# A change to a kernel

A Trainium2 kernel in raw Bass. Each change is traced through the code before it is run; then its result is given, and at the end why.

## The inputs

From the reference program:

~~~python
D_MODEL = 1024
BATCH = 1
SEQ = 256
DEPTH = 2
DEC_BATCH = 8
DEC_SEQ = 4
PAST_LEN = 2048
PAGE_SIZE = 128
N_EVEN = (DEPTH + 1) // 2
N_ODD = DEPTH // 2
CHUNK = 128
EPS = 1e-6
A_HEADS = 4
A_DK = 128
A_DV = 256
A_WIDTH = A_HEADS * A_DV
B_HEADS = 16
B_HEADDIM = 64
B_WIDTH = B_HEADS * B_HEADDIM
B_GROUPS = 2
B_STATE = 128
B_CONV = 4
B_CONV_DIM = B_WIDTH + 2 * B_GROUPS * B_STATE
C_HEADS = 8
C_DK = 128
C_DV = 256
C_WIDTH = C_HEADS * C_DV
ROPE_BASE = 10000.0
D_FF = 2816
FFN_CONV = 3
A_IN = 2 * A_HEADS * A_DK + A_WIDTH + 2 * A_HEADS + A_WIDTH
B_IN = B_WIDTH + B_CONV_DIM + B_HEADS
EVEN_IN = A_IN + B_IN
EVEN_MIX = A_WIDTH + B_WIDTH
ODD_IN = 2 * C_HEADS * C_DK + 2 * C_WIDTH
kernel_name = 'mlstm_ssd_retention_convffn_hybrid_step'
~~~

The reference program's inputs, by name, type and shape:

~~~text
x_prompt: float32 [1, 256, 1024]
x_sample: float32 [8, 4, 1024]
state_mlstm_C: float32 [1, 8, 4, 128, 256]
state_mlstm_n: float32 [1, 8, 4, 128]
state_mlstm_m: float32 [1, 8, 4]
state_ssd_conv: float32 [1, 8, 3, 1536]
state_ssd_h: float32 [1, 8, 16, 64, 128]
state_ret_S: float32 [1, 8, 8, 128, 256]
state_ffn_conv: float32 [2, 8, 2, 5632]
norm_mix_g: float32 [2, 1024]
norm_ffn_g: float32 [2, 1024]
norm_final_g: float32 [1024]
even_w_in: float32 [1, 1024, 5656]
mlstm_igate_b: float32 [1, 4]
mlstm_fgate_b: float32 [1, 4]
mlstm_norm_g: float32 [1, 1024]
ssd_conv_w: float32 [1, 4, 1536]
ssd_conv_b: float32 [1, 1536]
ssd_dt_bias: float32 [1, 16]
ssd_A_log: float32 [1, 16]
ssd_D: float32 [1, 16]
ssd_norm_g: float32 [1, 1024]
even_w_out: float32 [1, 2048, 1024]
odd_w_in: float32 [1, 1024, 6144]
ret_norm_g: float32 [1, 2048]
odd_w_out: float32 [1, 2048, 1024]
ffn_w_up: float32 [2, 1024, 5632]
ffn_conv_w: float32 [2, 3, 5632]
ffn_conv_b: float32 [2, 5632]
ffn_w_down: float32 [2, 2816, 1024]
~~~

## The kernel

This version passes the check below. Parts that the changes do not touch are left out, as marked.

~~~python
import math
from contextlib import ExitStack
import numpy as np
import concourse.bass as bass
from concourse import mybir
F32 = mybir.dt.float32
F32R = mybir.dt.float32r
ALU = mybir.AluOpType
ACT = mybir.ActivationFunctionType
P = 128
D = 1024
KD = D // P
TP, NB, TS = 256, 8, 4
NS = NB * TS
T = TP + NS
EPS = 1e-6
AH, AV = 4, 256
CH, CV = 8, 256
BH, BP, BG = 16, 64, 2
HG = BH // BG
GW = HG * BP
KSCALE = P ** -0.5
FF = 2816
KF = FF // P
XB = 12
W1, W2 = 3, 2
# ... lines 27 to 32 stand in the diff
LOG_GAMMA = [math.log1p(-2.0 ** (-5.0 - h)) for h in range(CH)]
EVEN = [("q", i) for i in range(AH)] + [("k", i) for i in range(AH)] + [("v", i) for i in range(8)] \
    + [("gates", 0)] + [("og", i) for i in range(8)] + [("z", i) for i in range(8)] \
    + [("xbc", i) for i in range(XB)]
ODD = [("rq", i) for i in range(CH)] + [("rk", i) for i in range(CH)] + [("rv", i) for i in range(16)] \
    + [("rg", i) for i in range(16)]
UP = [("up", i) for i in range(2 * KF)]
OUT = [("out", i) for i in range(KD)]
PHASES = [("even", EVEN, KD), ("even_out", OUT, 16), ("up0", UP, KD), ("down0", OUT, KF),
          ("odd", ODD, KD), ("odd_out", OUT, 16), ("up1", UP, KD), ("down1", OUT, KF)]
def plan_tiles():
    tiles, start, at = [], {}, 0
    for phase, kinds, k in PHASES:
        start[phase] = len(tiles)
        for n, (kind, i) in enumerate(kinds):
            first = at + n * k
            if k == 2 * CHUNK:
                first = at + (n // 4) * 4 * k + (n % 4) * CHUNK
# ... lines 51 to 54 left out
TILES, START, CHUNKS = plan_tiles()
BY_DVE = ("gates", "out", "rq", "rk")
def place(t, k):
    K, first = TILES[t][3:]
# ... lines 59 to 63 left out
def parts():
    t = 0
    while t < len(TILES):
        K = TILES[t][3]
# ... lines 68 to 80 left out
JOBS = []
def _jobs():
    def job(name, by):
# ... lines 84 to 90 stand in the diff
            job("abc1", "act")
        front(kind, 0)
        for h in range(n):
            if kind == "a" and h + 2 < n:
                job(f"abc{h + 2}", "act")
            job(f"{kind}o0{h}", "act")
            job(f"{kind}o1{h}", "act")
# ... lines 98 to 109 stand in the diff
    def turned_back(kind, h):
        for i in range(2):
            job(f"{kind}yt{2 * h + i}", "dve")
    job("norm0", "act")
    for i in range(8):
        job(f"v{i}", "dve")
    for name in ("col0", "col1", "adec", "sdec"):
        job(name, "dve")
    heads("a", AH, [f"xn{i}" for i in range(8)])
    for g in range(BG):
        job(f"bn{g}", "act")
    for g in range(BG):
        job(f"cb{g}", "dve")
    job("sbc0", "act")
    job("sbc1", "act")
# ... lines 125 to 131 stand in the diff
            job(f"su0.{h - SU0}", "dve")
    job("si1", "dve")
    job("sp0", "act")
    job("sp1", "act")
    for b in range(NB):
        job(f"su1.{b}", "dve")
    for i in range(8):
        job(f"sy{i}", "dve")
    for g in range(BG):
        job(f"sn{g}", "act")
    job("norm1", "act")
# ... lines 143 to 157 left out
CONST_W = _at
# ... lines 159 to 165 left out
VEC_W = _at
# ... lines 167 to 176 left out
def build(nc, xin, wts, consts, starts, vecs, sconv, fconv, c_in, r_in, h_in,
          y_out, c_out, cp_out, m_out, sconv_out, h_out, hp_out, r_out, rp_out, f_out):
    ctx = ExitStack()
    with ctx:
# ... lines 181 to 193 left out
        xT = keep.take("xT", [P, KD, T])
        hH = keep.take("hH", [P, KD, T], F32R)
        hL = keep.take("hL", [P, KD, T], F32R)
        hF = keep.take("hF", [P, KD, T])
# ... lines 198 to 200 left out
        cst = keep.take("cst", [P, CONST_W])
        vec = keep.take("vec", [P, VEC_W])
# ... lines 203 to 219 left out
        kg = att.take("kg", [P, 2, 2, P])
        kgm = att.take("kgm", [P, NB, P], F32R)
        at_num = att.at
        num = att.take("num", [P, 2, 3, AV + 1])
# ... lines 224 to 227 left out
        kgs = att.take("kgs", [P, P])
        kst = att.take("kst", [P, P], F32R)
        vst = att.take("vst", [P, AV + 2], F32R)
        stats = att.take("stats", [P, 3, 6])
        mv = att.take("mv", [P, 3, 2])
        sm = att.take("sm", [P, 8, 3])
# ... lines 234 to 244 left out
        even = Area(max(ml.at, y2.at))
        xbcT = even.take("xbcT", [P, XB, T])
        zT = even.take("zT", [P, 8, T])
        cols = even.take("cols", [P, 3, 2 * P])
# ... lines 249 to 282 left out
        yn = sd.take("yn", [P, 3, D])
# ... lines 284 to 293 left out
        def const(name):
            at, w = CONSTS[name]
            return cst[:, at:at + w]
# ... lines 297 to 302 left out
        bank = [ctx.enter_context(nc.psum_tensor(f"gemm{i}", [P, 512], F32)) for i in range(4)]
        mixb = [ctx.enter_context(nc.psum_tensor(f"mix{i}", [P, 512], F32)) for i in range(4)]
        def mb(name):
            return mixb[JOB[name] % 4]
        def sem(name):
            return ctx.enter_context(nc.semaphore(name))
        resets_in, kgm_ready, cm_ready = sem("resets_in"), sem("kgm_ready"), sem("cm_ready")
        x_in = [sem(f"x_in{i}") for i in range(2)]
        const_in, table_in, vec_in = sem("const_in"), sem("table_in"), sem("vec_in")
# ... lines 312 to 318 left out
        pst_out, fout_out, small_out, y_stored = (sem(n) for n in ("pst_out", "fout_out", "small_out", "y_stored"))
        act_step, dve_step, pool_step = sem("act_step"), sem("dve_step"), sem("pool_step")
        hi_ready, lo_ready, mid_read = sem("hi_ready"), sem("lo_ready"), sem("mid_read")
        gemm_done, mix_done = sem("gemm_done"), sem("mix_done")
        gemm_act, gemm_dve = sem("gemm_act"), sem("gemm_dve")
        mix_act, mix_dve = sem("mix_act"), sem("mix_dve")
# ... lines 325 to 330 left out
        var_ready, inv_ready, yn_ready = sem("var_ready"), sem("inv_ready"), sem("yn_ready")
        yhi_ready, ylo_ready = sem("yhi_ready"), sem("ylo_ready")
        xws_ready, exp2_ready, e_ready, xw_ready = (sem(n) for n in ("xws_ready", "exp2_ready", "e_ready", "xw_ready"))
        dec_ready, ynat_ready, bm_ready = sem("dec_ready"), sem("ynat_ready"), sem("bm_ready")
        zq_ready, sq2_ready, srs_ready, yg_ready = (sem(n) for n in ("zq_ready", "sq2_ready", "srs_ready", "yg_ready"))
        rope_ready, y_ready = sem("rope_ready"), sem("y_ready")
        ROW = [slice(i * NS, (i + 1) * NS) for i in range(3)]
        STACK = slice(0, 3 * NS)
        kst_hi, klo_ready = sem("kst_hi"), sem("klo_ready")
        vst_hi, vst_ready = sem("vst_hi"), sem("vst_ready")
        xt_ready, xst_hi, bst_hi = sem("xt_ready"), sem("xst_hi"), sem("bst_hi")
        class Steps:
            def __init__(self, eng, own_sem):
                self.eng, self.own, self.count, self.last = eng, own_sem, {}, None
            def do(self, ins, s=None):
                s = self.own if s is None else s
                self.count[s.name] = self.count.get(s.name, 0) + 1
                ins.then_inc(s, 1)
                self.last = (s, self.count[s.name])
            def settle(self):
                self.eng.wait_ge(*self.last)
# ... lines 352 to 355 left out
        def wait_job(eng, name):
            eng.wait_ge(mix_done, JOB[name] + 1)
        def wait_empty(eng, name):
            n = JOB[name]
            eng.wait_ge(mix_act if JOBS[n][1] == "act" else mix_dve, JOB_EMPTIED[n])
# ... lines 361 to 369 left out
            a = ap.unsqueeze(axis)
            return a.broadcast_to([*a.shape[:axis], n, *a.shape[axis + 1:]])
        YA = ((hH, hL), (YH, YL))
# ... lines 373 to 380 stand in the diff
            kind, h, _ = HEADS[hg]
            t = (c_out if out else c_in) if kind == "a" else (r_out if out else r_in)
            w = AV + 1 if kind == "a" else CV
            return t[h][:, 4 * x:4 * x + 4, :], w
        def state(n):
            return (st_a if HEADS[n // 2][0] == "a" else st_r)[n % SLOTS]
# ... lines 387 to 397 stand in the diff
                    c = at[0]
                    if c >= RING:
                        sp.wait_ge(lo_ready, c - RING + 1)
                    sp.dma_start(raw[:, c % RING, :], wts[c]).then_inc(raw_in[c % RING], 16)
                    at[0] += 1
            def load(n):
                if n >= SLOTS:
                    sp.wait_ge(st_out[n % SLOTS], 16 * (n // SLOTS))
                src, w = state_dram(n, False)
                sp.dma_start(state(n)[:, :, 0:w], src).then_inc(st_in[n % SLOTS], 16)
            def heads(kind, count, first, w):
                for h in range(count):
                    hg = first + h
                    wait_empty(sp, f"{kind}sp{h}")
                    sp.dma_start(cp_out[h] if kind == "a" else rp_out[h], pout[:, hg % 2, 0:w]).then_inc(pout_out[hg % 2], 16)
                    for x in range(2):
                        n = 2 * hg + x
                        wait_empty(sp, f"{kind}ss{h}.{4 * x + 3}")
                        dst, _ = state_dram(n, True)
                        sp.dma_start(dst, state(n)[:, :, 0:w]).then_inc(st_out[n % SLOTS], 16)
                    for n in range(2 * hg + SLOTS - 1, 2 * hg + SLOTS + 1):
                        if 2 * first + SLOTS <= n < 2 * (first + count):
                            load(n)
# ... lines 421 to 426 stand in the diff
            stream(16)
            for n in range(3):
                load(n)
            stream(E_OUT + 2 * RING)
            sp.wait_ge(silu_done, XB)
            sp.wait_ge(tail_done, XB)
# ... lines 433 to 435 left out
            sp.wait_ge(ylo_ready, 8)
            for i in range(SLOTS):
                sp.wait_ge(st_out[i], 16 * len(range(i, 2 * AH, SLOTS)))
            for i in range(2):
                sp.wait_ge(pout_out[i], 16 * (AH // 2))
            for n in range(SSLOTS):
                load_ssd(n)
            for n in range(BG * NB):
                g, b = divmod(n, NB)
                if n == NB:
                    for i in range(BG):
                        wait_empty(sp, f"sp{i}")
                        sp.dma_start(hp_out[:, i * GW:(i + 1) * GW], pst[:, i, :]).then_inc(pst_out, 16)
                wait_empty(sp, f"su{g}.{b}")
                sp.dma_start(h_out[b][:, g * GW:(g + 1) * GW], sts[n % SSLOTS]).then_inc(sts_out[n % SSLOTS], 16)
                m = n + SSLOTS - 2
                if SSLOTS <= m < BG * NB:
                    sp.wait_ge(sts_out[m % SSLOTS], 16)
                    load_ssd(m)
                if n == NB - 1:
                    for m in range(n + SSLOTS - 1, BG * NB):
                        sp.wait_ge(sts_out[m % SSLOTS], 16)
                        load_ssd(m)
            stream(R_IN + 16)
            for n in range(2 * AH, 2 * AH + SLOTS):
                load(n)
# ... lines 462 to 470 stand in the diff
            def tiles(ts, rhs, operand=None, k0=0, k1=None):
                K = TILES[ts[0]][3]
                k1 = K if k1 is None else k1
                for t in ts:
                    if t >= 4 and k0 == 0:
                        wait_tile_empty(pe, t - 4)
                for k in range(k0, k1):
                    if operand is not None:
                        pe.wait_ge(operand[0], operand[1] + k + 1)
                    for t in ts:
# ... lines 481 to 489 left out
                        last = mm(out, lo, xh, start=False, stop=(k == K - 1))
                        if k == K - 1:
                            last.then_inc(gemm_done, 1)
                        elif pos == CHUNK - 1:
                            last.then_inc(mid_read, 1)
# ... lines 495 to 502 left out
            def free_bank(name):
                n = JOB[name]
                assert n == turn_of[0], name
                turn_of[0] += 1
                if n >= 4:
                    wait_empty(pe, JOBS[n - 4][0])
                return mb(name)
            def norm(n):
                out = free_bank(f"norm{n}")[:, 0:T]
                for i in range(KD):
                    pe.wait_ge(sq_ready, KD * n + i + 1)
                    last = mm(out, ones, hF[:, i, :], start=(i == 0), stop=(i == KD - 1))
                last.then_inc(mix_done, 1)
            def normed(k):
                return hH[:, k, :], hL[:, k, :]
            def turn(name, src):
                out = free_bank(name)
                for g, (a, n) in enumerate(((0, P), (P, P), (TP, NS))):
                    last = nc.tensor.transpose(out[0:n, g * P:(g + 1) * P], src[:, a:a + n], ident)
                last.then_inc(mix_done, 1)
            def turn_back(name, src):
                out = free_bank(name)
                for g, (a, n) in enumerate(((0, P), (P, P), (TP, NS))):
                    last = nc.tensor.transpose(out[:, a:a + n], src(g)[0:n], ident[0:n, 0:n])
                last.then_inc(mix_done, 1)
# ... lines 528 to 531 left out
            def log_rows(name, rows, n, h):
                out = free_bank(name)
                one = ident[0:n, h:h + 1].broadcast_to([n, P])
                mm(out[:, 0:BLK], identR[:], drop[:], start=True, stop=False)
                mm(out[:, 0:TP], one, rows[0:n, 0:TP], start=False, stop=False)
                mm(out[:, TP:BLK], one, rows[0:n, P:T], start=False, stop=True).then_inc(mix_done, 1)
            def row_max(h):
                log_rows(f"abc{h}", nM, AH, h)
            def front(kind, h, qk):
                q, k = qk(h)
                if kind == "r":
                    pe.wait_ge(rope_ready, CH + h + 1)
                out = free_bank(f"{kind}sc{h}")
                scores(out, k, q).then_inc(mix_done, 1)
# ... lines 546 to 558 stand in the diff
                    ahead()
                out = free_bank(f"{kind}oi{h}")
                pe.wait_ge(qm_ready, hg + 1)
                for b in range(NB):
                    n = 2 * hg + b // 4
                    pe.wait_ge(st_in[n % SLOTS], 16 * (n // SLOTS + 1))
                    last = mm(out[0:NS, 0:w], qTm[:, hg % 2, b, :], state(n)[:, b % 4, 0:w],
                              start=(b == 0), stop=(b == NB - 1))
# ... lines 567 to 580 stand in the diff
                    turn_back(f"{kind}yt{2 * h + i}", lambda g: num[:, hg % 2, g, i * P:(i + 1) * P])
            def heads(kind, n, first, qk, va, w):
                for h in range(n):
                    if kind == "a" and h + 2 < n:
                        row_max(h + 2)
                    middle(kind, h, first + h, lambda g: va(g, h), w, (lambda: front(kind, h + 1, qk)) if h + 1 < n else None)
            def ffn(l):
                norm(2 * l + 1)
                t0 = START[f"up{l}"]
                tiles([t0, t0 + 1], normed, (xlo_ready, KD * (2 * l + 1)))
# ... lines 591 to 597 left out
            def gate_columns():
# ... lines 599 to 602 left out
                for h in range(AH):
                    last = mm(out[:, h * NB:(h + 1) * NB], ident[0:AH, h:h + 1].broadcast_to([AH, P]),
                              rsm[0:AH, 2, 0:NB], start=True, stop=True)
                last.then_inc(mix_done, 1)
                out = free_bank("sdec")
                mm(out[:, 0:NB * BH], ones[0:BH, :], dg[0:BH, :, :].rearrange("p b h -> p (b h)"),
                   start=True, stop=True).then_inc(mix_done, 1)
            pe.wait_ge(const_in, 16)
# ... lines 611 to 631 left out
            for g in range(BG):
                out = free_bank(f"cb{g}")
                scores(out, xbcT[:, 8 + g, :], xbcT[:, 10 + g, :]).then_inc(mix_done, 1)
            def say(h):
# ... lines 636 to 642 left out
                mm(out[0:NS, 2 * BP:3 * BP], e[0:NS, TP + P:BLK], x[0:NS, 2, :], start=True, stop=True)\
                    .then_inc(mix_done, 1)
# ... lines 645 to 648 left out
            def si(g):
                out = free_bank(f"si{g}")
                pe.wait_ge(cm_ready, 1)
                for b in range(NB):
                    n = g * NB + b
                    pe.wait_ge(sts_in[n % SSLOTS], 16 * (n // SSLOTS + 1))
                    last = mm(out[0:NS, :], cm[:, g, b, :], sts[n % SSLOTS], start=(b == 0), stop=(b == NB - 1))
                last.then_inc(mix_done, 1)
            def sp_(g):
                sl = slice(g * GW, (g + 1) * GW)
                out = free_bank(f"sp{g}")
                mm(out[:, :], bnat[:, 0, g, :], xdt[:, 0, sl], start=True, stop=False)
                mm(out[:, :], bnat[:, 1, g, :], xdt[:, 1, sl], start=False, stop=True).then_inc(mix_done, 1)
            def su(g, b):
                sl = slice(g * GW, (g + 1) * GW)
                out = free_bank(f"su{g}.{b}")
                mm(out[:, :], bm[STACK, b, g, :], xws[STACK, sl], start=True, stop=True).then_inc(mix_done, 1)
# ... lines 666 to 687 left out
            for g in range(BG):
                out = free_bank(f"sn{g}")
                for i in range(4):
                    pe.wait_ge(sq2_ready, 4 * g + i + 1)
                    last = mm(out[:, 0:T], ones, xbcT[:, 4 * g + i, :], start=(i == 0), stop=(i == 3))
                last.then_inc(mix_done, 1)
# ... lines 694 to 714 left out
        def _(eng):
# ... lines 716 to 718 left out
            def split(upto):
                while at[0] <= min(upto, CHUNKS - 1):
                    c = at[0]
                    eng.wait_ge(raw_in[c % RING], 16 * (c // RING + 1))
                    if c >= RING:
                        wait_read(eng, c - RING)
                    s.do(act(wh[:, c % RING, :], raw[:, c % RING, :], ACT.Copy), hi_ready)
                    at[0] += 1
# ... lines 727 to 730 left out
            eps = vec[:, VEC_W - 1:VEC_W]
            def log_and_exp():
                nc.scalar.preload_act_table_set("natural_log_exp_and_others")
            def norm(n):
                log_and_exp()
                if n:
                    eng.wait_ge(xlo_ready, KD * n)
# ... lines 738 to 742 left out
                for i in range(KD):
                    if n:
                        eng.wait_ge(x_ready, KD * (n - 1) + i + 1)
                    elif i % (KD // 2) == 0:
# ... lines 747 to 753 stand in the diff
                s.settle()
                s.do(act(rstd[:], rstd[:], ACT.Exp, scale=-0.5), rstd_ready)
                if n == 4:
                    return
                for i in range(KD):
                    eng.wait_ge(h_ready, KD * n + i + 1)
                    s.do(act(hH[:, i, :], hF[:, i, :], ACT.Copy), xhi_ready)
            def y_high(n, dst, src):
                s.do(act(dst, src, ACT.Copy), yhi_ready)
            def weights(kind, h, hg):
                sl = hg % 2
                if h >= 2:
                    wait_empty(eng, f"{kind}sc{h - 2}")
                if kind == "a":
                    wait_job(eng, f"abc{h}")
                    b = mb(f"abc{h}")
                    s.do(act(E[:, sl, 0:TP], b[:, 0:TP], ACT.Exp, bias=cols[:, 0, h:h + 1]))
                    s.do(act(E[:, sl, TP:TP + P], b[:, TP:TP + P], ACT.Exp, bias=cols[:, 1, h:h + 1]))
                    s.do(act(E[0:NS, sl, TP + P:BLK], b[0:NS, TP + P:BLK], ACT.Exp, bias=cols[0:NS, 2, h:h + 1]), mix_act)
                else:
                    s.do(act(E[:, sl, :], dist, ACT.Exp, scale=LOG_GAMMA[h]), exp_ready)
            def back(kind, h, Y):
                for i in range(2):
# ... lines 777 to 798 stand in the diff
                        wait_job(eng, f"{kind}o{g}{h}")
                        s.do(act(num[:, hg % 2, g, 0:w], mb(f"{kind}o{g}{h}")[:, 0:w], ACT.Copy), mix_act)
                    if hg >= 2:
# ... lines 802 to 808 stand in the diff
                    if hg == 0:
                        silu_x(XB - 2)
# ... lines 811 to 822 stand in the diff
                t0 = START[f"up{l}"]
                eng.wait_ge(zeroed, 4 + 2 * l)
                def silu(j):
# ... lines 826 to 829 left out
                def high(j):
                    eng.wait_ge(hid_ready, KF * l + j + 1)
                    s.do(act(HH[:, j, :], hidF[:, j % 3, :], ACT.Copy), hidhi_ready)
# ... lines 833 to 862 left out
            for t in range(T0, START["even_out"]):
# ... lines 864 to 892 left out
                elif kind == "og":
                    if i == 0:
                        eng.wait_ge(xlo_ready, KD)
# ... lines 896 to 898 left out
                elif kind == "xbc":
# ... lines 900 to 903 left out
                    s.do(act(p[:, W1:W1 + TP], b[:, 0:TP], ACT.Copy))
                    s.do(act(padded(p, W1)[:, :, W1:], smp(b), ACT.Copy), gemm_act)
                    if i >= 2:
                        silu_x(i - 2)
                if t == FRONT - 1:
                    log_and_exp()
# ... lines 910 to 915 stand in the diff
            for g in range(BG):
                wait_job(eng, f"bn{g}")
                b = mb(f"bn{g}")
                s.do(act(bnat[:, 0:2, g, :], b[:, 0:TP].rearrange("p (g n) -> p g n", g=2), ACT.Copy))
                s.do(act(bst[ROW[0], g, :], b[0:NS, TP:TP + P], ACT.Copy), bst_hi)
                s.do(act(bst[ROW[2], g, :], b[0:NS, TP:TP + P], ACT.Copy), bst_hi)
                s.do(act(bnat[0:NS, 2, g, :], b[0:NS, TP:TP + P], ACT.Copy), mix_act)
# ... lines 923 to 928 stand in the diff
                    wait_job(eng, f"say{h - 3}")
                b, x = mb(f"sbc{h}"), E2[:, h % 3, :]
                c = P + h
# ... lines 932 to 937 stand in the diff
            log_and_exp()
            for i in range(8):
                eng.wait_ge(zq_ready, i + 1)
                s.do(act(xbcT[:, i, :], zT[:, i, :], ACT.Square), sq2_ready)
            for g in range(BG):
                wait_job(eng, f"sn{g}")
                s.do(act(rst2[:, g, :], mb(f"sn{g}")[:, 0:T], ACT.Ln, scale=1.0 / GW, bias=eps), mix_act)
                s.settle()
                s.do(act(rst2[:, g, :], rst2[:, g, :], ACT.Exp, scale=-0.5), srs_ready)
# ... lines 947 to 954 left out
            for j in range(len(ODD)):
# ... lines 956 to 964 left out
                elif kind == "rg":
                    wait_tile(eng, t)
                    if i == 8:
                        eng.wait_ge(xlo_ready, 3 * KD)
# ... lines 969 to 976 left out
        def _(eng):
            s = Steps(eng, dve_step)
            do, settle = s.do, s.settle
            ts, tt, stt = nc.vector.tensor_scalar, nc.vector.tensor_tensor, nc.vector.scalar_tensor_tensor
            copy = nc.vector.tensor_copy
            at = [0]
            def split(upto):
                while at[0] <= min(upto, CHUNKS - 1):
                    c = at[0]
                    eng.wait_ge(hi_ready, c + 1)
                    if c >= RING:
                        wait_read(eng, c - RING)
                    do(tt(wl[:, c % RING, :], raw[:, c % RING, :], wh[:, c % RING, :].bitcast(F32), ALU.subtract), lo_ready)
                    at[0] += 1
# ... lines 991 to 997 stand in the diff
                        do(stt(out=hF[:, i, :], in0=xT[:, i, :], scalar=v(f"norm{n}", i), in1=rstd[:],
                               op0=ALU.mult, op1=ALU.mult), h_ready if n < 4 else y_ready)
                    if i and n < 4:
                        eng.wait_ge(xhi_ready, KD * n + i)
                        do(tt(hL[:, i - 1, :], hF[:, i - 1, :], hH[:, i - 1, :].bitcast(F32), ALU.subtract), xlo_ready)
            def out_tiles(phase, n):
                for i in range(KD):
                    t = START[phase] + i
                    split(last_chunk(t) + 3)
# ... lines 1007 to 1015 left out
            def column(s_, i, g):
                n = NS if g == 2 else P
                return cols[0:n, g, P * s_ + i:P * s_ + i + 1]
            def front(kind, h, hg):
                sl = hg % 2
                if kind == "a":
                    wait_empty(eng, f"abc{h}")
                else:
                    eng.wait_ge(exp_ready, h + 1)
                wait_job(eng, f"{kind}sc{h}")
                b = mb(f"{kind}sc{h}")
                do(stt(out=Sp[:, sl, 0:TP + P], in0=b[:, 0:TP + P], scalar=KSCALE, in1=E[:, sl, 0:TP + P],
# ... lines 1028 to 1064 stand in the diff
                for g in range(3):
                    do(nc.vector.bn_stats(out=stats[0:NS if g == 2 else P, g, :], in_=num[0:NS if g == 2 else P, sl, g, 0:CV]))
                if kind == "a":
                    den = num[:, sl, :, AV]
                    do(stt(out=sm[:, 0, :], in0=den, scalar=-1.0, in1=den, op0=ALU.mult, op1=ALU.max))
                settle()
                for g in range(3):
                    do(nc.vector.bn_aggr(out=mv[0:NS if g == 2 else P, g, :], in_=stats[0:NS if g == 2 else P, g, :]))
                if kind == "a":
                    do(tt(sm[:, 1, :], sm[:, 0, :], cols[:, :, 64 + h], ALU.max))
                    settle()
                    do(nc.vector.reciprocal(sm[:, 2, :], sm[:, 1, :]))
                    settle()
# ... lines 1078 to 1089 stand in the diff
                    n = NS if g == 2 else P
                    do(ts(num[0:n, sl, g, 0:CV], num[0:n, sl, g, 0:CV], mv[0:n, g, 0:1], sm[0:n, 7, g:g + 1],
                          ALU.subtract, ALU.mult), yn_ready if g == 2 else None)
            def back(kind, h):
                for i in range(2):
                    n = 2 * h + i
                    wait_job(eng, f"{kind}yt{n}")
                    if n >= 2:
                        eng.wait_ge(ylo_ready, (16 if kind == "r" else 0) + n - 1)
                    if kind == "a":
                        gate, gain = hF[:, n, :], v("ag", n)
                    else:
                        gate, gain = (gT[:, n, :] if n < 8 else hF[:, n - 8, :]), v("rg", n)
                    do(stt(out=yF[:, n % 2, :], in0=mb(f"{kind}yt{n}")[:, 0:T], scalar=gain, in1=gate,
# ... lines 1104 to 1117 stand in the diff
                do(ts(y, x[:, 0:width], taps[0], bias, ALU.mult, ALU.add))
                for j in range(1, len(taps)):
                    settle()
                    do(stt(out=y, in0=x[:, j:j + width], scalar=taps[j], in1=y, op0=ALU.mult, op1=ALU.add),
                       conv_done if j == len(taps) - 1 else None)
            def ffn(l):
                norm(2 * l + 1)
                t0 = START[f"up{l}"]
                for j in range(KF + 2):
# ... lines 1127 to 1137 left out
                    if 1 <= j <= KF:
                        p, sl = j - 1, (j - 1) % 2
# ... lines 1140 to 1152 left out
            def gate_rows(t):
# ... lines 1154 to 1185 left out
                first = smp(li)[:, :, 0]
# ... lines 1187 to 1277 left out
            def su(g, b_):
                x = sts[(g * NB + b_) % SSLOTS]
                if g and b_ % 2:
                    x3 = x.rearrange("p (h e) -> p h e", h=HG)
                    do(tt(x3, x3, bc(sdec[:, b_, g * HG:(g + 1) * HG], 2, BP), ALU.mult))
                wait_job(eng, f"su{g}.{b_}")
                if g and b_ % 2:
                    settle()
                else:
                    eng.wait_ge(dec_ready, NB + b_ // 2 + 1 if g else b_ + 1)
                do(tt(x, mb(f"su{g}.{b_}")[:, :], x, ALU.add), mix_dve)
            for h in range(BH + 1):
                if h < BH:
                    wait_empty(eng, f"sbc{h}")
                    x, c = E2[:, h % 3, :], cbm[:, h // HG, :]
                    for part in ((slice(0, P), slice(0, TP + P)), (slice(0, NS), slice(TP + P, BLK))):
# ... lines 1294 to 1310 stand in the diff
            si(1)
            add_si(1)
            for b_ in range(NB):
                su(1, b_)
            for i in range(8):
                wait_job(eng, f"sy{i}")
                do(stt(out=ty[:, i % 2, :], in0=xbcT[:, i, :], scalar=v("D", i), in1=mb(f"sy{i}")[:, 0:T],
                       op0=ALU.mult, op1=ALU.add), mix_dve)
# ... lines 1319 to 1327 left out
            out_tiles("even_out", 0)
# ... lines 1329 to 1355 left out
        def _(eng):
# ... lines 1357 to 1378 left out
            def queries(kind, h, hg, q):
                if hg >= 2:
                    kk, hh, _ = HEADS[hg - 2]
                    wait_job(eng, f"{kk}oi{hh}")
# ... lines 1383 to 1385 left out
            def back(kind, h, Y):
                for i in range(2):
                    n = 2 * h + i
                    eng.wait_ge(yhi_ready, (16 if kind == "r" else 0) + n + 1)
                    hi, lo = Y[n // 8]
                    do(tt(lo[:, n % 8, :], yF[:, n % 2, :], hi[:, n % 8, :].bitcast(F32), ALU.subtract), ylo_ready)
            def heads(kind, count, first, q, Y, w, values):
# ... lines 1393 to 1398 stand in the diff
                    settle()
                    if h:
                        wait_job(eng, f"{kind}ss{h - 1}.{NB - 1}")
                    do(tt(kgm[STACK], bc(kst[STACK].bitcast(F32), 1, NB), bc(mine[STACK], 2, P), ALU.mult), kgm_ready)
                    eng.wait_ge(vst_hi, 2 * hg + 2)
                    settle()
                    do(tt(vst[ROW[2], 0:w], values(h), vst[ROW[0], 0:w].bitcast(F32), ALU.subtract), vst_ready)
                    settle()
                    if h + 1 < count:
# ... lines 1408 to 1463 left out
            for j in range(2 * CH):
                i = j % CH
                wait_tile_empty(eng, START["odd"] + j)
# ... lines 1467 to 1470 left out
            for i in range(SLOTS):
                eng.wait_ge(st_out[i], 16 * len(range(i, 2 * (AH + CH), SLOTS)))
            for i in range(2):
                eng.wait_ge(pout_out[i], 16 * ((AH + CH) // 2))
# ... lines 1475 to 1480 left out
def constants():
# ... lines 1482 to 1504 left out
    rk = np.zeros((P, 3, CH))
# ... lines 1506 to 1511 left out
def starts():
    first = np.zeros(T)
    first[0] = 1
# ... lines 1515 to 1518 left out
def kernel(**inputs):
# ... lines 1520 to 1528 left out
    xin = np.ascontiguousarray(np.swapaxes(tiled(tokens), 1, 2))
# ... lines 1530 to 1545 left out
    vecs = np.zeros((P, VEC_W), np.float32)
# ... lines 1547 to 1585 left out
    y = untiled(np.swapaxes(r["y_out"], 1, 2))
# ... lines 1587 to 1589 left out
    sc = untiled(np.swapaxes(r["sconv_out"], 1, 2))
# ... lines 1591 to 1599 left out
~~~

## The check

Each version is built for the chip and then run in the instruction-level simulator with its race detector on. The run must end, and the outputs must be finite and agree with the reference within bounds. A version can fail by a data race, a semaphore race, a deadlock, NaN or inf, wrong values, a read of memory that it has not written, or a refusal by the build. The simulator fills memory that was never written with NaN and refuses most reads of bytes that still belong to an earlier tile.

## Change 1, to the kernel above

~~~diff
--- before.py
+++ after.py
@@ -27,6 +27,7 @@
 CHUNK = 8
 RING = 4
 SI0, SU0 = 6, BH - NB
+TOGETHER = {"a": 1, "r": 2}
 SLOTS = 5
 SSLOTS = 11
 BLK = 2 * P + P + NS
@@ -84,7 +85,7 @@
         JOBS.append((name, by))
     def front(kind, h):
         job(f"{kind}sc{h}", "dve")
-        job(f"{kind}kn{h}", "dve")
+        job(f"{kind}kn{h}", "act")
     def heads(kind, n, tail=()):
         if kind == "a":
             job("abc0", "act")
@@ -98,12 +99,12 @@
             job(f"{kind}sp{h}", "act")
             if h + 1 < n:
                 front(kind, h + 1)
-            job(f"{kind}oi{h}", "dve")
+            job(f"{kind}oi{h}", "act")
             job(f"{kind}os{h}", "dve")
+            for b in range(TOGETHER[kind] - 1, NB, TOGETHER[kind]):
+                job(f"{kind}ss{h}.{b}", "dve")
             if h:
                 turned_back(kind, h - 1)
-            for b in range(NB):
-                job(f"{kind}ss{h}.{b}", "dve")
         for name in tail:
             job(name, "dve")
         turned_back(kind, n - 1)
@@ -125,7 +126,7 @@
     for h in range(BH):
         if h + 2 < BH:
             job(f"sbc{h + 2}", "act")
-        job(f"say{h}", "dve")
+        job(f"say{h}", "act" if h >= SU0 else "dve")
         if h == SI0:
             job("si0", "dve")
         if h >= SU0:
@@ -373,8 +374,8 @@
         YR = ((hH, hL), (RH, RL))
         T0 = START["even"]
         XBC0 = T0 + 33
-        COLS = T0 + 29
-        FRONT = START["even_out"] - 2
+        COLS = T0 + 27
+        FRONT = T0 + 30
         HEADS = [("a", h, h) for h in range(AH)] + [("r", h, AH + h) for h in range(CH)]
         def state_dram(n, out):
             hg, x = divmod(n, 2)
@@ -387,11 +388,6 @@
         block = ctx.enter_context(nc.Block())
         @block.sync
         def _(sp):
-            for i in range(2):
-                half = slice(i * KD // 2, (i + 1) * KD // 2)
-                sp.dma_start(xT[:, half, :], xin[:, half, :]).then_inc(x_in[i], 16)
-            sp.dma_start(vec[:], vecs).then_inc(vec_in, 16)
-            sp.dma_start(cst[:, 0:2 * P], consts[:, 0:2 * P]).then_inc(const_in, 16)
             at = [0]
             def stream(end):
                 while at[0] < end:
@@ -421,6 +417,13 @@
             def load_ssd(n):
                 g, b = divmod(n, NB)
                 sp.dma_start(sts[n % SSLOTS], h_in[b][:, g * GW:(g + 1) * GW]).then_inc(sts_in[n % SSLOTS], 16)
+            for i in range(2):
+                half = slice(i * KD // 2, (i + 1) * KD // 2)
+                sp.dma_start(xT[:, half, :], xin[:, half, :]).then_inc(x_in[i], 16)
+                if i == 0:
+                    sp.dma_start(cst[:, 0:2 * P], consts[:, 0:2 * P]).then_inc(const_in, 16)
+            stream(2)
+            sp.dma_start(vec[:], vecs).then_inc(vec_in, 16)
             stream(RING)
             sp.dma_start(cst[:, 2 * P:], consts[:, 2 * P:]).then_inc(table_in, 16)
             sp.dma_start(resets[0:BH], starts).then_inc(resets_in, 16)
@@ -462,9 +465,10 @@
             stream(R_OUT + 2 * RING)
             heads("r", CH, AH, CV)
             stream(CHUNKS)
-            sp.wait_ge(y_ready, KD)
-            sp.dma_start(y_out, hF[:]).then_inc(y_stored, 16)
-            sp.wait_ge(y_stored, 16)
+            for i in range(0, KD, 2):
+                sp.wait_ge(y_ready, i + 2)
+                sp.dma_start(y_out[:, i:i + 2, :], hF[:, i:i + 2, :]).then_inc(y_stored, 16)
+            sp.wait_ge(y_stored, 16 * KD // 2)
         @block.tensor
         def _(pe):
             mm = nc.tensor.matmul
@@ -546,13 +550,14 @@
                 turn(f"{kind}kn{h}", k)
             def middle(kind, h, hg, va, w, ahead):
                 s = Sp[:, hg % 2, :]
-                wait_empty(pe, f"{kind}kn{h}")
+                wait_empty(pe, f"{kind}sc{h}")
                 out = free_bank(f"{kind}o0{h}")
                 mm(out[:, 0:w], s[:, 0:P], va(0), start=True, stop=True).then_inc(mix_done, 1)
                 out = free_bank(f"{kind}o1{h}")
                 mm(out[:, 0:w], s[:, P:TP], va(0), start=True, stop=False)
                 mm(out[:, 0:w], s[:, TP:TP + P], va(1), start=False, stop=True).then_inc(mix_done, 1)
                 out = free_bank(f"{kind}sp{h}")
+                wait_empty(pe, f"{kind}kn{h}")
                 mm(out[:, 0:w], kg[:, hg % 2, 0, :], va(0), start=True, stop=False)
                 mm(out[:, 0:w], kg[:, hg % 2, 1, :], va(1), start=False, stop=True).then_inc(mix_done, 1)
                 if ahead is not None:
@@ -567,14 +572,17 @@
                 last.then_inc(mix_done, 1)
                 out = free_bank(f"{kind}os{h}")
                 mm(out[0:NS, 0:w], s[0:NS, TP + P:BLK], va(2)[0:NS], start=True, stop=True).then_inc(mix_done, 1)
+                pe.wait_ge(kgm_ready, hg + 1)
+                pe.wait_ge(vst_ready, hg + 1)
+                even, m = w + w % 2, TOGETHER[kind]
+                for b in range(m - 1, NB, m):
+                    out = free_bank(f"{kind}ss{h}.{b}")
+                    for i in range(m):
+                        last = mm(out[:, i * even:(i + 1) * even], kgm[STACK, b - m + 1 + i, :], vst[STACK, 0:even],
+                                  start=True, stop=True)
+                    last.then_inc(mix_done, 1)
                 if h:
                     back(kind, h - 1, hg - 1)
-                pe.wait_ge(kgm_ready, hg + 1)
-                pe.wait_ge(vst_ready, hg + 1)
-                for b in range(NB):
-                    out = free_bank(f"{kind}ss{h}.{b}")
-                    even = w + w % 2
-                    mm(out[:, 0:even], kgm[STACK, b, :], vst[STACK, 0:even], start=True, stop=True).then_inc(mix_done, 1)
             def back(kind, h, hg):
                 pe.wait_ge(yn_ready, hg + 1)
                 for i in range(2):
@@ -747,7 +755,7 @@
                         eng.wait_ge(x_in[i // (KD // 2)], 16)
                     s.do(act(hF[:, i, :], xT[:, i, :], ACT.Square), sq_ready)
                 if n == 0:
-                    split(0)
+                    split(1)
                     eng.wait_ge(vec_in, 16)
                 wait_job(eng, f"norm{n}")
                 s.do(act(rstd[:], mb(f"norm{n}")[:, 0:T], ACT.Ln, scale=1.0 / D, bias=eps), mix_act)
@@ -777,22 +785,36 @@
                     n = 2 * h + i
                     wait_empty(eng, f"{kind}yt{n}")
                     y_high(n, Y[n // 8][0][:, n % 8, :], yF[:, n % 2, :])
+            def keys(kind, h, hg):
+                wait_job(eng, f"{kind}kn{h}")
+                b = mb(f"{kind}kn{h}")
+                def wk(g, n):
+                    if kind == "a":
+                        return cols[0:n, g, 96 + h:97 + h]
+                    return const("retk")[0:n, g * CH + h:g * CH + h + 1]
+                for g in range(2):
+                    s.do(act(kg[:, hg % 2, g, :], b[:, g * P:(g + 1) * P], ACT.Copy, scale=wk(g, P)))
+                if hg:
+                    eng.wait_ge(kgm_ready, hg)
+                for dst in (kst[ROW[0]], kst[ROW[2]], kgs[0:NS]):
+                    s.do(act(dst, b[0:NS, TP:TP + P], ACT.Copy, scale=wk(2, NS)), mix_act if dst.dtype == F32 else kst_hi)
+            def inverse(hg):
+                eng.wait_ge(var_ready, hg + 1)
+                s.do(act(sm[:, 5, :], sm[:, 4, :], ACT.Ln, bias=eps))
+                s.settle()
+                s.do(act(sm[:, 6, :], sm[:, 5, :], ACT.Exp, scale=-0.5), inv_ready)
             def heads(kind, count, first, Y, w, values):
                 if kind == "r":
                     log_and_exp()
                     eng.wait_ge(rope_ready, 2 * CH)
                     weights(kind, 0, first)
                     weights(kind, 1, first + 1)
+                    keys(kind, 0, first)
                 eng.wait_ge(zeroed, 3 if kind == "a" else 5)
                 if kind == "a":
                     s.do(act(vst[STACK, AV + 1:AV + 2], ones[STACK, 0:1], ACT.Copy, scale=0.0))
                 for h in range(count):
                     hg = first + h
-                    wait_empty(eng, f"{kind}kn{h}")
-                    if hg:
-                        eng.wait_ge(kgm_ready, hg)
-                    s.do(act(kst[ROW[0]], kgs[0:NS], ACT.Copy), kst_hi)
-                    s.do(act(kst[ROW[2]], kgs[0:NS], ACT.Copy), kst_hi)
                     if h + 2 < count:
                         weights(kind, h + 2, hg + 2)
                     for g in range(2):
@@ -802,7 +824,10 @@
                         eng.wait_ge(pout_out[hg % 2], 16 * (hg // 2))
                     wait_job(eng, f"{kind}sp{h}")
                     s.do(act(pout[:, hg % 2, 0:w], mb(f"{kind}sp{h}")[:, 0:w], ACT.Copy), mix_act)
+                    if h + 1 < count:
+                        keys(kind, h + 1, hg + 1)
                     if h:
+                        inverse(hg - 1)
                         wait_job(eng, f"{kind}ss{h - 1}.{NB - 1}")
                     for row in ROW[0:2]:
                         s.do(act(vst[row, 0:w], values(h), ACT.Copy), vst_hi)
@@ -811,12 +836,12 @@
                         silu_x(XB - 1)
                         log_and_exp()
                         split(E_OUT + RING - 1)
+                    wait_job(eng, f"{kind}oi{h}")
+                    wq = cols[0:NS, 2, 32 + h:33 + h] if kind == "a" else const("retq")[0:NS, h:h + 1]
+                    s.do(act(num[0:NS, hg % 2, 2, 0:w], mb(f"{kind}oi{h}")[0:NS, 0:w], ACT.Copy, scale=wq), mix_act)
                     if h:
                         back(kind, h - 1, Y)
-                    eng.wait_ge(var_ready, hg + 1)
-                    s.do(act(sm[:, 5, :], sm[:, 4, :], ACT.Ln, bias=eps))
-                    s.settle()
-                    s.do(act(sm[:, 6, :], sm[:, 5, :], ACT.Exp, scale=-0.5), inv_ready)
+                inverse(first + count - 1)
                 back(kind, count - 1, Y)
             def ffn(l):
                 norm(2 * l + 1)
@@ -910,6 +935,7 @@
                     wait_empty(eng, "sdec")
                     weights("a", 0, 0)
                     weights("a", 1, 1)
+                    keys("a", 0, 0)
             heads("a", AH, 0, YA, AV + 1, lambda h: vA[0:NS, 2, h, :])
             for i in (3, 4):
                 eng.wait_ge(st_out[i], 16)
@@ -923,6 +949,11 @@
             eng.wait_ge(xt_ready, 1)
             for row in ROW[0:2]:
                 s.do(act(xws[row, :], yn[0:NS, 0, :], ACT.Copy), xst_hi)
+            def empty_say(h):
+                wait_job(eng, f"say{h}")
+                b, sl = mb(f"say{h}"), slice(h * BP, (h + 1) * BP)
+                s.do(act(yn[:, 0:2, sl], b[:, 0:2 * BP].rearrange("p (g n) -> p g n", g=2), ACT.Copy))
+                s.do(act(yn[0:NS, 2, sl], b[0:NS, 2 * BP:3 * BP], ACT.Copy), mix_act)
             for h in range(BH):
                 wait_job(eng, f"sbc{h}")
                 if h >= 3:
@@ -932,6 +963,10 @@
                 s.do(act(x[:, 0:TP], b[:, 0:TP], ACT.Exp, bias=cols[:, 0, c:c + 1]))
                 s.do(act(x[:, TP:TP + P], b[:, TP:TP + P], ACT.Exp, bias=cols[:, 1, c:c + 1]))
                 s.do(act(x[0:NS, TP + P:BLK], b[0:NS, TP + P:BLK], ACT.Exp, bias=cols[0:NS, 2, c:c + 1]), mix_act)
+                if h - 2 >= SU0:
+                    empty_say(h - 2)
+            for h in (BH - 2, BH - 1):
+                empty_say(h)
             for g in range(BG):
                 wait_job(eng, f"sp{g}")
                 s.do(act(pst[:, g, :], mb(f"sp{g}")[:, :], ACT.Copy), mix_act)
@@ -991,7 +1026,7 @@
             def norm(n):
                 if n == 0:
                     eng.wait_ge(vec_in, 16)
-                    split(0)
+                    split(1)
                 eng.wait_ge(rstd_ready, n + 1)
                 for i in range(KD + 1):
                     if i < KD:
@@ -1028,37 +1063,21 @@
                        op0=ALU.mult, op1=ALU.mult))
                 do(stt(out=Sp[0:NS, sl, TP + P:BLK], in0=b[0:NS, TP + P:BLK], scalar=KSCALE,
                        in1=E[0:NS, sl, TP + P:BLK], op0=ALU.mult, op1=ALU.mult), mix_dve)
-                wait_job(eng, f"{kind}kn{h}")
-                b = mb(f"{kind}kn{h}")
-                if kind == "a":
-                    wk = [column(0, 96 + h, g) for g in range(3)]
-                else:
-                    rk = const("retk")
-                    wk = [rk[0:NS if g == 2 else P, g * CH + h:g * CH + h + 1] for g in range(3)]
-                for g in range(2):
-                    do(ts(kg[:, sl, g, :], b[:, g * P:(g + 1) * P], wk[g], None, ALU.mult))
-                if hg:
-                    eng.wait_ge(klo_ready, hg)
-                do(ts(kgs[0:NS], b[0:NS, TP:TP + P], wk[2], None, ALU.mult), mix_dve)
             def middle(kind, h, hg, w):
                 sl = hg % 2
-                wait_job(eng, f"{kind}oi{h}")
-                wq = column(0, 32 + h, 2) if kind == "a" else const("retq")[0:NS, h:h + 1]
                 y = num[0:NS, sl, 2, 0:w]
-                do(ts(y, mb(f"{kind}oi{h}")[0:NS, 0:w], wq, None, ALU.mult), mix_dve)
+                wait_empty(eng, f"{kind}oi{h}")
                 wait_job(eng, f"{kind}os{h}")
-                settle()
                 do(tt(y, mb(f"{kind}os{h}")[0:NS, 0:w], y, ALU.add), mix_dve)
-                if h:
-                    back(kind, h - 1)
-                for b_ in range(NB):
+                m = TOGETHER[kind]
+                for b_ in range(m - 1, NB, m):
                     n = 2 * hg + b_ // 4
                     wait_job(eng, f"{kind}ss{h}.{b_}")
                     dec = adec[:, h, b_:b_ + 1] if kind == "a" else math.exp(LOG_GAMMA[h] * TS)
-                    x = state(n)[:, b_ % 4, 0:w]
-                    do(stt(out=x, in0=x, scalar=dec, in1=mb(f"{kind}ss{h}.{b_}")[:, 0:w],
+                    x = state(n)[:, b_ % 4 - m + 1:b_ % 4 + 1, 0:w]
+                    do(stt(out=x, in0=x, scalar=dec, in1=mb(f"{kind}ss{h}.{b_}")[:, 0:m * w].rearrange("p (m w) -> p m w", m=m),
                            op0=ALU.mult, op1=ALU.add), mix_dve)
-            def head_norm(kind, h, hg):
+            def statistics(kind, h, hg):
                 sl = hg % 2
                 settle()
                 wait_empty(eng, f"{kind}o1{h}")
@@ -1078,12 +1097,15 @@
                     do(tt(sm[:, 3, :], mv[:, :, 1], sm[:, 2, :], ALU.mult))
                     settle()
                     do(tt(sm[:, 4, :], sm[:, 3, :], sm[:, 2, :], ALU.mult), var_ready)
-                    eng.wait_ge(inv_ready, hg + 1)
-                    do(tt(sm[:, 7, :], sm[:, 6, :], sm[:, 2, :], ALU.mult))
                 else:
                     settle()
                     do(copy(sm[:, 4, :], mv[:, :, 1]), var_ready)
-                    eng.wait_ge(inv_ready, hg + 1)
+            def normalise(kind, h, hg):
+                sl = hg % 2
+                eng.wait_ge(inv_ready, hg + 1)
+                if kind == "a":
+                    do(tt(sm[:, 7, :], sm[:, 6, :], sm[:, 2, :], ALU.mult))
+                else:
                     do(copy(sm[:, 7, :], sm[:, 6, :]))
                 settle()
                 for g in range(3):
@@ -1104,14 +1126,22 @@
                            op0=ALU.mult, op1=ALU.mult), mix_dve)
             def heads(kind, count, first, w):
                 for h in range(count):
+                    hg = first + h
+                    if h:
+                        statistics(kind, h - 1, hg - 1)
                     if h + 1 < count:
-                        front(kind, h + 1, first + h + 1)
-                    if first + h == 0:
+                        front(kind, h + 1, hg + 1)
+                    if h:
+                        normalise(kind, h - 1, hg - 1)
+                    if hg == 0:
                         convolve_x(XB - 1)
-                    middle(kind, h, first + h, w)
-                    if first + h == 0:
+                    middle(kind, h, hg, w)
+                    if hg == 0:
                         split(E_OUT + RING - 1)
-                    head_norm(kind, h, first + h)
+                    if h:
+                        back(kind, h - 1)
+                statistics(kind, count - 1, first + count - 1)
+                normalise(kind, count - 1, first + count - 1)
             def convolve(n, x, width, taps, bias):
                 eng.wait_ge(fill_done, n + 1)
                 y = cy[:, n % 4, 0:width]
@@ -1294,17 +1324,20 @@
                         do(tt(x[part], x[part], c[part], ALU.mult),
                            e_ready if part[0].stop == NS else None)
                 if h:
-                    wait_job(eng, f"say{h - 1}")
-                    b = mb(f"say{h - 1}")
-                    sl = slice((h - 1) * BP, h * BP)
+                    m = h - 1
+                if h and m >= SU0:
+                    wait_empty(eng, f"say{m}")
+                    su(0, m - SU0)
+                elif h:
+                    wait_job(eng, f"say{m}")
+                    b = mb(f"say{m}")
+                    sl = slice(m * BP, h * BP)
                     do(copy(yn[:, 0:2, sl], b[:, 0:2 * BP].rearrange("p (g n) -> p g n", g=2)))
                     do(copy(yn[0:NS, 2, sl], b[0:NS, 2 * BP:3 * BP]), mix_dve)
                     if h - 1 == SI0:
                         si(0)
                     if h == HG:
                         add_si(0)
-                    if h - 1 >= SU0:
-                        su(0, h - 1 - SU0)
             for g in range(2):
                 x = xdt[:, g, :].rearrange("p (h e) -> p h e", h=BH)
                 do(tt(x, x, bc(cols[:, g, P + 96:P + 96 + BH], 2, BP), ALU.mult), xw_ready if g else None)
@@ -1393,6 +1426,7 @@
                 queries(kind, 0, first, q(0))
                 for h in range(count):
                     hg = first + h
+                    wait_empty(eng, f"{kind}kn{h}")
                     eng.wait_ge(kst_hi, 2 * hg + 2)
                     settle()
                     do(tt(kst[ROW[1]], kgs[0:NS], kst[ROW[0]].bitcast(F32), ALU.subtract), klo_ready)
~~~

### Trace

1. Hunks in order.
 - `TOGETHER` added.
 - `kn` and `oi` become "act" jobs; `ss` jobs thin out for r and move ahead of `yt`; `say{h}` becomes "act" for h >= SU0.
 - `COLS`, `FRONT` move to T0+27 and T0+30.
 - SP start loads reordered; `y_out` stored in pairs on `y_stored`.
 - PE: `sc` and `kn` waits, paired `ss` matmuls, `back` moved.
 - ACT: `split(1)`, `keys`, `inverse`, `oi` copy, `empty_say`; touches kg, kst, kgs, num, sm, yn.
 - DVE: `front` loses kn, `middle` pairs, `head_norm` splits in two, `heads` reordered, SSD loop branches on m.
 - Pool: one `wait_empty`.

2. Does ACT raise `mix_act` in JOBS order? JOBS for a: abc0, abc1, sc0, kn0, then per head abc{h+2}, o0, o1, sp, sc', kn', oi. ACT code: weights 0, weights 1, `keys("a", 0, 0)`, then weights h+2, the two num copies, pout, `keys(h+1)`, `oi`. Same order. In the `for dst in` loop of `keys` only kgs has dtype F32, so one `mix_act` and two `kst_hi` per head; Pool's `2 * hg + 2` holds.
 For r, `keys(kind, 0, first)` precedes o0, matching the jobs.
 SSD: jobs run sbc10, say8, su0.0, sbc11, say9 ... sbc15, say13, say14, say15. ACT does sbc10 then `empty_say(8)` at h=10, sbc15 then say13 at h=15, then 14 and 15. It matches.

3. DVE job order: sc', os, ss, yt. `heads` does front(h+1), middle(h) (os then ss), back(h-1). It agrees, and PE puts `back` after ss too. In the SSD loop si0 falls at h=7 (m=6) and `add_si(0)` at h=8 (m=7), both in the `elif`; su0.0 at h=9. Kept.

4. Paired states. For r, m=2, b = 1, 3, 5, 7, w=256, even=256: columns 0:256 and 256:512, 2048 bytes, one bank. The second `start=True` clears written bits in the bank, but the Trainium skill's PSUM page says data stays, and nothing accumulates there. DVE at b=5: n=2hg+1, rows 0:2 of the slot, against kgm 4 and 5. For a, m=1 and 258 columns are written, 257 read. SP waits on ss.3 and ss.7, Pool and ACT on ss.7: all exist.

5. Can `keys(h+1)` overwrite live bytes? kg slot (hg+1)%2 was last read by sp{h-1}; ACT has waited on sp{h}. kst and kgs are read by Pool until its kgm instruction; `eng.wait_ge(kgm_ready, hg)` with argument hg+1 covers that head, and klo is settled before it. Pool reads kgs after `wait_empty` on kn. PE reads kg only after `wait_empty(pe, kn)`, and Sp after `sc` is emptied. Closed.

6. num. ACT writes `num[0:NS, hg % 2, 2, 0:w]`; the last reader is PE's yt of head h-2. ACT passed `wait_empty` on that yt in `back(h-2)` during trip h-1. DVE adds os after `wait_empty(oi)`, which replaces the dropped settle. `statistics` begins with a settle and waits on o1.

7. sm and mv are single. `statistics(h)` comes after `normalise(h-1)` on DVE, and that one waited `inv_ready`, so ACT's read of sm[4] is over. ACT rewrites sm[5] and sm[6] only after the next `var_ready`. In a, sm[2] stays until `normalise`. `front(h+1)` between them touches neither.

8. A cycle in trip h? ACT: o0, o1, sp, keys(h+1), inverse(hg-1), vst, oi, back(h-1). keys needs PE's kn' (bank of o0, emptied) and Pool's kgm for hg, which needs only kst_hi and ss{h-1}.7. inverse needs `statistics(h-1)`, the first work of DVE's trip. DVE's front needs sc', whose bank comes free from abc{h+2} for a middle a head. normalise needs `inv_ready`, reached without it. middle needs oi from ACT: PE's oi takes o1's bank and qm. PE's ss takes vst_ready from Pool after vst_hi. PE's yt then needs `yn_ready` hg, given before middle. No cycle.
 Trip 0: ACT now waits `kgm_ready` 1 before `silu_x(XB-2)`. That hangs only if Pool waits on silu before its heads; Pool's lines there are left out and the printed ones show no such wait. ACT's early `split(E_OUT + RING - 1)` needs lo up to E_OUT-1, which the even tiles already demanded.

9. SSD handover. At h=9 DVE first raises e_ready 10, then waits say8 emptied; ACT empties it after sbc10, whose bank is that of say6, already emptied; say8 takes si0's bank, emptied at h=7. At h=16 DVE waits say15, so `add_si(1)` reads columns 512:1024 of yn after ACT's copies. Does ACT overwrite yn while older readers run? say8 follows si0's emptying by DVE, after say6's copy into the same tile; the reader that DVE waited for comes first. The waits before the loop are left out.

10. FRONT and COLS. z tiles are 25 to 32, so T0+29 is a z tile. `if t == FRONT - 1` stands at loop level in ACT, not inside the xbc branch. col, adec and sdec jobs stay before abc0 and ACT waits `sdec` emptied before reading cols 96+h. PE's and DVE's uses of FRONT and COLS are left out, as are the areas. kst is now first written before `wait_ge(zeroed, 3)`; what the third memset fills is left out, though all 96 STACK rows are written by ACT and Pool anyway.

11. Legality. `ACT.Copy` with a [P, 1] scale: the ScalarE tables page of the Trainium skill allows scale as a per-partition SBUF pointer. Source PSUM rows 0:32, outputs at 0 and 64, as the old copies had. `retk`, `retq` lie in cst beside `dist`, which ACT already reads.

12. Start and end. SP sends two chunks, then vec; ACT's `split(1)` waits raw_in 0 and 1 only, and DVE's waits hi_ready 1 and 2, below RING. `y_ready` is awaited at 2, 4, 6, 8; four stores give 64 = `16 * KD // 2`. Only the full total is awaited.

13. Weighing: no printed line yields a fault. The riskiest new access is ACT's early write of kst and kgs for the next head, closed by `eng.wait_ge(kgm_ready, hg)`. What remains is the earlier FRONT with its hidden users. The forecast is a pass.

Verdict before the run: it passes the check (chance of passing: 73 in 100).

### Result

The version passed the check.

## Why change 1 passed

A near version failed with a data race:

~~~text
PsumBankConflict: PSUM bank conflict (core 0): PE WRITE(mix0) and the earlier Activation READ(mix0) both use PSUM bank 4, partitions 0-31, and nothing orders them: the earlier instruction is Activation instruction #279 and engine PE is only synchronized with Activation instructions through #276.
Prior Instruction I-9474 : ACT Activation out=[dt.float32@E2_125_set+800:[[1248, 32], [1, 32]]] in=[dt.float32@mix0_set+384:[[512, 32], [1, 32]], dt.float32@cols_96_set+650:[[768, 32], [1, 1]], 1, 0] func=ActivationFunctionType.Exp  update:S[mix_act]++1
[cut]
~~~

From that version to this one:

~~~diff
--- before.py
+++ after.py
@@ -964,7 +964,8 @@
                 s.do(act(x[:, TP:TP + P], b[:, TP:TP + P], ACT.Exp, bias=cols[:, 1, c:c + 1]))
                 s.do(act(x[0:NS, TP + P:BLK], b[0:NS, TP + P:BLK], ACT.Exp, bias=cols[0:NS, 2, c:c + 1]), mix_act)
-                if h - 1 >= SU0:
-                    empty_say(h - 1)
-            empty_say(BH - 1)
+                if h - 2 >= SU0:
+                    empty_say(h - 2)
+            for h in (BH - 2, BH - 1):
+                empty_say(h)
             for g in range(BG):
                 wait_job(eng, f"sp{g}")
@@ -1426,4 +1427,5 @@
                 for h in range(count):
                     hg = first + h
+                    wait_empty(eng, f"{kind}kn{h}")
                     eng.wait_ge(kst_hi, 2 * hg + 2)
                     settle()
~~~

The easiest place to break was the order in which ACT raises `mix_act`. `wait_empty` waits for one count, `JOB_EMPTIED[n]`, so the count is true only if ACT empties its jobs in JOBS order. JOBS puts `job(f"sbc{h + 2}", "act")` ahead of `job(f"say{h}", ...)`: sbc10, say8, su0.0, sbc11, say9. `if h - 2 >= SU0: empty_say(h - 2)` gives that order: say8 after sbc10, say13 after sbc15, then say14 and say15.

The near version called `empty_say(h - 1)`, so ACT emptied say8 after sbc9, before sbc10. The increment of say8 then met the wait for sbc10. The message fits. The bias operand `cols_96_set+650` is 2 * 256 + 138, and 138 = P + 10, so #279 is the last Exp of sbc10; `E2_125_set+800` is 416 + 384, slot 10 % 3 = 1. PE is ordered only through #276, likely the final copy of say8. The PE write is likely say9, four jobs after sbc10 and so on the same bank; the message does not name it. The other line that differs, Pool's `wait_empty` on kn, plays no part in this message: it orders Pool's read of kgs, which ACT writes after the two copies that raise `kst_hi`.

The counting rule comes from the code. The message and the Trainium skill's PSUM page both forbid two engines on one bank and quadrant unordered.

The trace in hindsight. The forecast was right. Step 2 decided it: it matched ACT's `sbc10 then empty_say(8)` with JOBS, the order that the near version got wrong, and step 9 placed sbc10 and say8 on the banks of say6 and si0 correctly. The closing step ranked the early kst and kgs writes as riskier.

False: step 11, "Source PSUM rows 0:32 ... as the old copies had". The old copies read `kgs[0:NS]`, which is SBUF; the rows match, but not the source memory. Also false is the word "only" in step 8's "needs only kst_hi and ss{h-1}.7": Pool's new `wait_empty` on kn stands before the kgm instruction too. ACT's earlier `keys` of that head meets it, so the finding of no cycle stands.

Steps 8 (Pool's silu waits, `wait_read`), 9 (the `add_si` body, waits before the loop) and 10 (users of FRONT and COLS, the zeroing memsets) rested on left-out lines. The pass settles these for the simulator, not the chip.

To carry over. When a job moves to another engine and emptiness is tested by a cumulative count, compare that engine's actual emptying order with the job list; a swapped pair lets one job's increment satisfy the wait for another's bank.
